# A change to a kernel

A Trainium2 kernel in raw Bass. Each change is traced through the code before it is run; then its result is given, and at the end why.

## The inputs

From the reference program:

~~~python
D_MODEL = 1024
BATCH = 1
SEQ = 256
DEPTH = 2
HEAD_DIM = 64
FOX_HEADS = 4
SB_HEADS = 4
MLA_HEADS = 4
MLA_Q_RANK = 256
MLA_KV_RANK = 128
MLA_NOPE_DIM = 64
MLA_ROPE_DIM = 32
MLA_V_DIM = 128
ROPE_THETA = 10000.0
BLOCK_Q = 128
FOX_W = FOX_HEADS * HEAD_DIM
SB_W = SB_HEADS * HEAD_DIM
MLA_W = MLA_HEADS * MLA_V_DIM
MIX_W = FOX_W + SB_W + MLA_W
IN_SPLITS = (FOX_W, FOX_W, FOX_W, FOX_HEADS, SB_W, SB_W, SB_W, MLA_Q_RANK, MLA_KV_RANK, MLA_ROPE_DIM)
IN_W = sum(IN_SPLITS)
PEER_HEADS = 8
PEER_NKEYS = 128
PEER_EXPERTS = PEER_NKEYS * PEER_NKEYS
PEER_QDIM = 128
PEER_TOPK = 16
TOKEN_CHUNK = 128
PLE_DIM = 256
EPS = 1e-6
kernel_name = "hymba_fox_stickbreak_mla_peer_trunk"
_drawn_inputs = setup_inputs
def setup_inputs(seed: int = 0) -> dict:
    key = jax.random.key(seed)
    ks = jax.random.split(key, 24)
    f32 = jnp.float32
    def normal(k, shape, scale):
        return jax.random.normal(k, shape, f32) * scale
    def gain(k, shape):
        return 1.0 + 0.02 * jax.random.normal(k, shape, f32)
    return {
        "x": normal(ks[0], (BATCH, SEQ, D_MODEL), 1.0),
        "p": normal(ks[1], (DEPTH, BATCH, SEQ, PLE_DIM), 1.0),
        "positions": jnp.broadcast_to(jnp.arange(SEQ, dtype=jnp.int32), (BATCH, SEQ)),
        "norm_mix_g": gain(ks[2], (DEPTH, D_MODEL)),
        "w_in": normal(ks[3], (DEPTH, D_MODEL, IN_W), D_MODEL ** -0.5),
        "b_forget": jax.random.uniform(ks[4], (DEPTH, FOX_HEADS), f32, 1.0, 5.0),
        "mla_q_norm_g": gain(ks[5], (DEPTH, MLA_Q_RANK)),
        "w_uq": normal(ks[6], (DEPTH, MLA_Q_RANK, MLA_HEADS * (MLA_NOPE_DIM + MLA_ROPE_DIM)), MLA_Q_RANK ** -0.5),
        "mla_kv_norm_g": gain(ks[7], (DEPTH, MLA_KV_RANK)),
        "w_ukv": normal(ks[8], (DEPTH, MLA_KV_RANK, MLA_HEADS * (MLA_NOPE_DIM + MLA_V_DIM)), MLA_KV_RANK ** -0.5),
        "mix_out_norm_g": gain(ks[9], (DEPTH, MIX_W)),
        "w_o": normal(ks[10], (DEPTH, MIX_W, D_MODEL), MIX_W ** -0.5),
        "norm_ffn_g": gain(ks[11], (DEPTH, D_MODEL)),
        "peer_w_query": normal(ks[12], (DEPTH, D_MODEL, PEER_HEADS * PEER_QDIM), D_MODEL ** -0.5),
        "peer_sub_keys": normal(ks[13], (DEPTH, PEER_HEADS, 2, PEER_NKEYS, PEER_QDIM // 2), (PEER_QDIM // 2) ** -0.5),
        "peer_u": normal(ks[14], (DEPTH, PEER_EXPERTS, D_MODEL), D_MODEL ** -0.5),
        "peer_v": normal(ks[15], (DEPTH, PEER_EXPERTS, D_MODEL), PEER_HEADS ** -0.5),
        "w_ple": normal(ks[16], (DEPTH, PLE_DIM, D_MODEL), PLE_DIM ** -0.5),
        "ple_norm_g": gain(ks[17], (DEPTH, D_MODEL)),
        "w_ple_gate": normal(ks[18], (DEPTH, D_MODEL, D_MODEL), D_MODEL ** -0.5),
        "final_norm_g": gain(ks[19], (D_MODEL,)),
    }
def setup_inputs(seed=0):
    import zlib
    import numpy as np
    out = dict(_drawn_inputs(seed))
    spreads = {}
    factors = {'mla_q_norm_g': 2.987, 'ple_norm_g': 24.427, 'final_norm_g': 8.086}
    for name, (base, spread) in spreads.items():
        noise = np.random.default_rng([zlib.crc32(name.encode()), seed]).standard_normal(out[name].shape)
        drawn = base * np.exp(spread * noise) if base else spread * noise
        out[name] = __import__('jax').numpy.asarray(drawn.astype(out[name].dtype))
    for name, factor in factors.items():
        out[name] = (out[name] * factor).astype(out[name].dtype)
    return out
~~~

## The kernel

This version passes the check below. Parts that the changes do not touch are left out, as marked.

~~~python
from contextlib import ExitStack
import numpy as np
import concourse.bass as bass
from concourse import mybir
ALU = mybir.AluOpType
ACT = mybir.ActivationFunctionType
AX_X = mybir.AxisListType.X
F32 = mybir.dt.float32
I32 = mybir.dt.int32
U32 = mybir.dt.uint32
P = 128
D = 1024
KT = D // P
SEQ, TILES, DEPTH = 256, 2, 2
STEPS = DEPTH * TILES
HEADS, HD = 4, 64
NOPE, ROPE, VD = 64, 32, 128
QK = NOPE + ROPE
QR, KVR = 256, 128
FOX_SCALE, MLA_SCALE = HD ** -0.5, QK ** -0.5
IN_W = 3 * 256 + 4 + 3 * 256 + QR + KVR + ROPE
EPS = 1e-6
PH, NKEY, TOPK = 8, 128, 16
EXPERTS = NKEY * NKEY
PAIRS = PH * TOPK
RING = 8
WRING, WSLOT = 3, 2048
HELD = KT // 2 + 1
KEPT = WRING
OUT_HELD = KT // 2 - 1
NEG = -1e30
HALF = ROPE // 2
C_ID, C_LE, C_GT, C_STRICT, C_LATER, C_BLOCK, C_FREQ, C_IOTA, C_ONE = 0, 128, 256, 384, 512, 640, 704, 720, 736
C_W = 737
HALF_P, HALF_D = P // 2, D // 2
TILES_PE = [(0, 0), (1, 1), (1, 0), (0, 1)]
COPIES = len(TILES_PE)
G_MIX, G_Q, G_KV, G_OUT, G_PLE, G_W = 0, 8, 10, 11, 19, 27
IN_LOADS = [("in", k) for k in range(KT)]
REST_LOADS = [("out", k) for k in range(OUT_HELD)]
EMBED_LOADS = [("gate", k) for k in range(KT // 2)]
CHUNKS, CHUNK_HEADS = 4, PH // 4
CHUNK_PAIRS = CHUNK_HEADS * TOPK
def layer_tile(s):
    return s // TILES, s % TILES
def weight_order():
    order = [(kind, k, 0) for kind, k in REST_LOADS] + [("ple", 0, 0)]
    for w in range(STEPS):
        if w >= 1:
            order += [(kind, k, w - 1) for kind, k in EMBED_LOADS
                      if w < STEPS - 1 or k < KEPT]
        if w + 1 < STEPS:
            order += [(kind, k, w + 1) for kind, k in (IN_LOADS if w >= 1 else []) + REST_LOADS]
    return order
SLAB = 2.4
FRONT = [5] + [SLAB] * KT
LEAVE = [2, 2, 3]
HOPS = [2, 2, 2, 3, 3, 4, 4, 4, 3, 2.5, 2, 2, 1.5, 1.5]
REST = HOPS + [SLAB] * (KT // 2) + [5] + [SLAB] * (KT // 2) + [3]
CHOOSE = [2.3] * 6
EMBED = [3] + [SLAB] * 4
def window_turns(w):
    turns = CHOOSE * (CHUNKS - 1) if w == 0 else EMBED
    if w + 1 < STEPS:
        return turns + (FRONT + LEAVE if w >= 1 else []) + REST + CHOOSE * CHUNKS + [2]
    return turns + [2, 2, 96]
def gate_heads(s, c):
    if s == 0:
        return slice(c * CHUNK_HEADS, (c + 1) * CHUNK_HEADS)
    return slice(0, PH) if c == CHUNKS - 1 else None
class Shares:
    def __init__(self, stream, step):
        self.stream, self.step, self.turns, self.n, self.sent = stream, step, window_turns(step), 0, 0
    def __call__(self):
        self.n += 1
        assert self.n <= len(self.turns)
        a, b = self.sent, round(PAIRS * sum(self.turns[:self.n]) / sum(self.turns))
        if self.n < len(self.turns):
            b = max(a, b - self.stream.behind)
        self.sent = b
        self.stream(self.step, a, b)
class Stream:
    def __init__(self, body, behind=0):
        self.body, self.behind = body, behind
    def __call__(self, step, a, b):
        for k in range(a, b):
            self.body(step, k)
def walk(stream, parts):
    def nothing():
        pass
    ahead = parts["ahead"]
    parts["front"](0, ahead)
    parts["leave"](0, ahead)
    parts["rest"](0, ahead)
    parts["choose"](0, 0, ahead)
    parts["leave"](1, nothing)
    for w in range(STEPS):
        parts["begin"](w)
        turn = Shares(stream, w)
        if w == 0:
            for c in range(1, CHUNKS):
                parts["choose"](0, c, turn)
        if w >= 1:
            parts["lift"](w - 1)
            parts["embed"](w - 1, turn)
        if w + 1 < STEPS:
            if w >= 1:
                parts["front"](w + 1, turn)
                parts["leave"](w + 1, turn)
            parts["rest"](w + 1, turn)
            for c in range(CHUNKS):
                parts["choose"](w + 1, c, turn)
        else:
            turn()
            parts["finish"](0)
            turn()
            parts["lift"](w)
        assert turn.n == len(turn.turns) - 1
        turn()
    parts["begin"](STEPS)
    parts["embed"](STEPS - 1, nothing)
    parts["finish"](1)
def trunk(nc, x, p_t, pos, gains, forget_b, ffn_g, final_g, w_in, w_latent, w_out, w_query, keys,
          rows, w_ple, w_gate, consts, out):
    with ExitStack() as ctx:
        def sb(name, shape, dt=F32):
            return ctx.enter_context(nc.sbuf_tensor(name, shape, dt))
        def sem(name):
            return ctx.enter_context(nc.semaphore(name))
        ring = sb("ring", [P, RING, 2 * D])
        wring = sb("wring", [P, WRING, WSLOT])
        h = sb("h", [P, TILES, D])
        hT = sb("hT", [P, KT, P])
        y = sb("y", [P, D])
        xc = sb("xc", [P, 2, D])
        wa = sb("wa", [P, 2048])
        wb = sb("wb", [P, 2048])
        cst = sb("cst", [P, C_W])
        gn = sb("gn", [P, DEPTH, G_W])
        fb = sb("fb", [P, DEPTH, HEADS])
        row_gain = sb("row_gain", [P, D])
        held = sb("held", [P, HELD, WSLOT])
        held_latent = sb("held_latent", [P, 6 * 256])
        held_keys = sb("held_keys", [P, PH * NKEY])
        lifts = sb("lifts", [P, TILES, D])
# ... lines 146 to 160 left out
        FT = sb("FT", [P, SEQ])
        peak = sb("peak", [P, 2, HEADS])
        den = sb("den", [P, 2, HEADS])
        ffn_r = sb("ffn_r", [P, 2])
        ssq = sb("ssq", [P, 3])
        inv = sb("inv", [P, 4, 3])
# ... lines 167 to 170 left out
        gate = sb("gate", [P, 2, PAIRS])
        ids = sb("ids", [P, 2, PAIRS], I32)
        table_spare = sb("table_spare", [P, 1])
        pre = sb("pre", [P, RING])
        gel = sb("gel", [P, RING])
        act_w = sb("act_w", [P, RING])
        diag = sb("diag", [P, RING, HALF_P])
        acc = ctx.enter_context(nc.psum_tensor("acc", [P, 2, 512], F32))
        bank = [ctx.enter_context(nc.psum_tensor(f"bank{i}", [P, 512], F32)) for i in range(6)]
        ident = cst[:, C_ID:C_ID + P]
# ... lines 181 to 186 left out
        block_id = cst[:, C_BLOCK:C_BLOCK + HALF_P]
# ... lines 188 to 206 left out
        best_i = part_i[:, 1]
        pT = (lifts[:, 1, 0:2 * SEQ].rearrange("p (a s) -> p a s", a=2), kTf[:])
        hT_next = xc[:, 1, :].rearrange("p (k c) -> p k c", k=KT)
        queryT = y[:, :].rearrange("p (h c) -> p h c", h=PH)
        def rows_of(r):
            return slice(r * HALF_P, (r + 1) * HALF_P)
        def cols_of(c):
            return slice(c * HALF_D, (c + 1) * HALF_D)
        def score(hp):
            hd, half = divmod(hp, 2)
            return bank[4 * half + hd // 4][:, hd % 4 * P:hd % 4 * P + P]
# ... lines 218 to 223 left out
        row_gain_in = sem("row_gain_in")
        held_in = [sem(f"held_in{i}") for i in range(HELD)]
        lift_read = sem("lift_read")
# ... lines 227 to 236 left out
        row_used = sem("row_used")
# ... lines 238 to 240 left out
        dve_done = sem("dve_done")
        act_done = sem("act_done")
# ... lines 243 to 247 left out
        hT_ready = sem("hT_ready")
# ... lines 249 to 288 left out
        gate_half = sem("gate_half")
        sig_ready = sem("sig_ready")
        result_ready = sem("result_ready")
        stored = sem("stored")
        def leave_banks(s):
            return (bank[2], bank[3]) if s == 1 else (bank[0], bank[1])
        def out_banks(s):
            b = ((1, 3), (4, 0), (5, 2)) if s == 0 else ((2, 3), (4, 5), (0, 1))
            return [([bank[i] for i in pair], slab) for pair, slab in zip(b, (0, 1, 3))]
        order = weight_order()
        block = ctx.enter_context(nc.Block())
        def wait_products(eng, kind, s, last=KT):
            eng.wait_ge(weight_used, 1 + max(n for n, (a, k, b) in enumerate(order) if (a, b) == (kind, s) and k <= last))
        def front_banks(s):
            return [acc[:, 0, :], acc[:, 1, :], acc[:, 0, :], acc[:, 1, :]] if s == 1 else [b[:, :] for b in bank[2:6]]
        def waiter(eng):
            seen = {}
            def next_of(s, n=1):
                seen[s.name] = seen.get(s.name, 0) + n
                eng.wait_ge(s, seen[s.name])
            return next_of
        @block.sync
        def _(sp):
            def load(dst, src, s):
                sp.dma_start(dst, src).then_inc(s, 16)
            load(h[:, 0, :], x[0:P, :], x_in[0])
            load(cst[:], consts, consts_in)
# ... lines 316 to 331 left out
            def slab(i):
                return held[:, i, :].rearrange("p (a n) -> p a n", a=2)
            def load_p(l):
                load(pT[l], p_t[l * 2 * P:(l + 1) * 2 * P, :].rearrange("(a p) s -> p a s", p=P), pT_in[l])
            for n, (kind, k, s) in enumerate(order):
# ... lines 337 to 358 left out
                if (kind, k, s) == ("gate", 2, STEPS - 2):
                    sp.wait_ge(query_ready, 2 * STEPS)
                    load_p(1)
                    load(slab(0), source["ple"](l, 0), held_in[0])
# ... lines 363 to 366 left out
                else:
                    dst = wring[:, n % WRING, 0:src.shape[1]]
                sp.dma_start(dst, src).then_inc(weight_in[n % WRING], 16)
                if n == WRING - 1:
                    load(row_gain[:], ffn_g[0].partition_broadcast(P), row_gain_in)
            sp.wait_ge(ids_ready, CHUNKS * STEPS)
            load(row_gain[:], final_g.partition_broadcast(P), row_gain_in)
            for t in range(TILES):
                for c in range(2):
                    sp.wait_ge(result_ready, 2 * t + c + 1)
                    cols = slice(c * 512, (c + 1) * 512)
                    sp.dma_start(out[t * P:(t + 1) * P, cols], (y, wa[:, D:])[t][:, cols]).then_inc(stored, 16)
            sp.wait_ge(stored, 16 * 2 * TILES)
        @block.gpsimd
        def _(pool):
            for n in range(STEPS * PAIRS):
                w, k = divmod(n, PAIRS)
                if k % CHUNK_PAIRS == 0:
                    pool.wait_ge(ids_ready, n // CHUNK_PAIRS + 1)
                if n < RING:
                    pool.wait_ge(slab_used, n + 1)
                else:
                    pool.wait_ge(row_used, n - RING + 1)
                pool.indirect_dma_start(
                    out=ring[:, n % RING, :], out_offset=None, in_=rows,
                    in_offset=bass.IndirectOffsetOnAxis(ap=ids[:, w % 2, k:k + 1], axis=0),
                ).then_inc(row_in[n % RING], 16)
        @block.tensor
        def _(pe):
            next_of = waiter(pe)
            used = [0]
            def weights(ahead_by=0):
                n = used[0] + ahead_by
                pe.wait_ge(weight_in[n % WRING], 16 * (n // WRING + 1))
                return wring[:, n % WRING, :]
            def release(last):
                used[0] += 1
                last.then_inc(weight_used, 1)
            def experts(step, k):
                n = step * PAIRS + k
                j = n % RING
                pe.wait_ge(diag_ready, n + 1)
                for r, c in TILES_PE:
                    last = pe.matmul(acc[rows_of(c), r, :], diag[rows_of(r), j, :], ring[rows_of(r), j, D:][:, cols_of(c)],
                                     start=False, stop=True, skip_group_check=True)
                last.then_inc(row_used, 1)
            def begin(w):
                if w == STEPS:
                    return
                if w >= 1:
                    pe.wait_ge(acc_read, COPIES * w)
                else:
                    next_of(heads_ready, 2)
                for r, c in TILES_PE:
                    pe.matmul(acc[rows_of(c), r, :], block_id[rows_of(r), :], h[rows_of(r), w % 2, cols_of(c)],
                              start=True, stop=True, skip_group_check=True)
            def turn_half(src, half):
                for k in range(half * KT // 2, (half + 1) * KT // 2):
                    last = pe.transpose(bank[half][:, k % 4 * P:k % 4 * P + P], src[:, k * P:(k + 1) * P], ident)
                last.then_inc(turned, 1)
            def turn_rows(src):
                for half in range(2):
                    turn_half(src, half)
# ... lines 430 to 456 left out
            def turn_probs(s, src):
                l, t = layer_tile(s)
                next_of(probs_ready, HEADS)
                for kt in range(t + 1):
                    for hd in range(HEADS):
                        last = pe.transpose(bank[2 + kt][:, hd * P:(hd + 1) * P], src[:, hd, kt * P:(kt + 1) * P], ident)
                last.then_inc(probs_turned, 1)
            def weigh(s, dst, src, v, width):
                l, t = layer_tile(s)
                for hd in range(HEADS):
                    for kt in range(t + 1):
                        last = pe.matmul(dst[:, hd * width:(hd + 1) * width], src[:, kt, hd * P:(hd + 1) * P],
                                         v(kt, hd), start=(kt == 0), stop=(kt == t))
                last.then_inc(attended, 1)
# ... lines 471 to 528 left out
            def turn_group(g):
                next_of(group_in)
                for k in (2 * g, 2 * g + 1):
                    last = pe.transpose(bank[5][:, k * P:(k + 1) * P], y[:, k * P:(k + 1) * P], ident)
                last.then_inc(group_turned, 1)
# ... lines 534 to 666 left out
            def products(l, t, w, b):
                for c in range(2):
                    for k in range(2):
                        last = pe.matmul(b[c][:, :], pT[l][:, k, t * P:(t + 1) * P],
                                         w[:, k * D + c * 512:k * D + c * 512 + 512], start=(k == 0), stop=(k == 1))
                return last
            def choose(s, c, turn):
                if (s, c) == (0, 1):
                    next_of(latT_ready)
                    next_of(cum_copied)
                    pe.wait_ge(pT_in[0], 16)
                    products(0, 0, weights(), bank[2:4]).then_inc(lift_made, 1)
                elif (s, c) == (0, 3):
                    next_of(lift_copied, 2)
                    release(products(0, 1, weights(), bank[2:4]))
                for _ in CHOOSE:
                    turn()
            def lift(s):
                l, t = layer_tile(s)
                if l == 0:
                    return
                if s == STEPS - 2:
                    next_of(held_in[0], 16)
                    pe.wait_ge(pT_in[1], 16)
                if s == STEPS - 1:
                    pe.wait_ge(lift_read, 2)
                products(l, t, held[:, 0, :], bank[4:6])
            def embed(s, turn):
                l, t = layer_tile(s)
                for half in range(2):
                    pe.wait_ge(acc_read, COPIES * s + COPIES // 2 * (half + 1))
                    turn_half(h[:, t, :], half)
                turn()
                def gate(c, k, w):
                    for a in range(2):
                        last = pe.matmul(bank[2 + c][:, :], hT[:, 2 * k + a, :],
                                         w[:, a * D + c * 512:a * D + c * 512 + 512],
                                         start=(k == 0 and a == 0), stop=(k == KT // 2 - 1 and a == 1))
                    return last
                if s < STEPS - 1:
                    for k in range(KT // 2):
                        if k % (KT // 4) == 0:
                            next_of(hT_ready)
                        kept = l == DEPTH - 1 and k >= KEPT
                        if kept:
                            next_of(held_in[1], 16)
                        w = held[:, 1, :] if kept else weights()
                        last = gate(0, k, w)
                        if k == KT // 2 - 1:
                            last.then_inc(gate_half, 1)
                        last = gate(1, k, w)
                        if kept:
                            last.then_inc(gate_half, 1)
                        else:
                            release(last)
                        turn()
                    return
                for c in range(2):
                    for k in range(KT // 2):
                        if c == 0 and k % (KT // 4) == 0:
                            next_of(hT_ready)
                        w = wring[:, (len(order) - KEPT + k) % WRING, :] if k < KEPT else held[:, 1, :]
                        last = gate(c, k, w)
                    last.then_inc(gate_half, 1)
            walk(Stream(experts, 2), {"front": front, "leave": leave, "rest": rest, "choose": choose, "embed": embed, "lift": lift,
                                       "begin": begin, "finish": lambda t: None, "ahead": ahead})
        @block.scalar
        def _(act):
            next_of = waiter(act)
            def experts(step, k):
                n = step * PAIRS + k
                j = n % RING
                act.wait_ge(dotted, n + 1)
                act.activation(gel[:, j:j + 1], pre[:, j:j + 1], ACT.Gelu).then_inc(gelued, 1)
                act.wait_ge(gelued, n + 1)
                act.activation(act_w[:, j:j + 1], gate[:, step % 2, k:k + 1], ACT.Copy,
                               scale=gel[:, j:j + 1]).then_inc(weighted, 1)
                act.wait_ge(weighted, n + 1)
                act.activation(diag[:, j, :], block_id, ACT.Copy, scale=act_w[:, j:j + 1]).then_inc(diag_ready, 1)
            class GatedStream(Stream):
                def __call__(self, step, a, b):
                    if b > a:
                        act.wait_ge(gate_ready, CHUNKS + step if step else -(-b // CHUNK_PAIRS))
                    Stream.__call__(self, step, a, b)
            def exps(s, src, slot, scale):
                l, t = layer_tile(s)
                next_of(peak_ready)
                for hd in range(HEADS):
                    act.activation(src[:, hd, 0:(t + 1) * P], src[:, hd, 0:(t + 1) * P], ACT.Exp,
                                   bias=peak[:, slot, hd:hd + 1], scale=scale,
                                   accum_out=den[:, slot, hd:hd + 1]).then_inc(probs_ready, 1)
            def copy_probsT(s):
                l, t = layer_tile(s)
                next_of(probs_turned)
                for kt in range(t + 1):
                    act.activation(probsT[:, kt, :], bank[2 + kt][:, :], ACT.Copy).then_inc(probsT_ready, 1)
            def copy_heads(s):
                l, t = layer_tile(s)
# ... lines 765 to 774 left out
            def ahead():
                n = ahead_turn[0]
                ahead_turn[0] += 1
                if n == 1:
                    act.wait_ge(angles_ready, 2)
                    act.activation(sin[:], ang[:], ACT.Sin).then_inc(trig_ready, 1)
                    act.activation(cos[:], turns_n[:], ACT.Sin).then_inc(trig_ready, 1)
                if n == 22:
                    next_of(ahead_heads)
                    copy_heads(1)
            def front(s, turn):
                for _ in FRONT:
                    turn()
# ... lines 788 to 859 left out
            def choose(s, c, turn):
# ... lines 861 to 869 left out
                if (s, c) in ((0, 1), (0, 3)):
# ... lines 871 to 874 left out
                    for half in range(2):
                        act.activation(lifts[:, c // 2, half * 512:(half + 1) * 512], bank[2 + half][:, :],
                                       ACT.Copy).then_inc(lift_copied, 1)
            def begin(w):
                if w == 0:
                    act.activation(table_spare[:], ident[:, 0:1], ACT.Gelu).then_inc(act_done, 1)
                    next_of(act_done)
            def embed(s, turn):
                for _ in EMBED:
                    turn()
                act.activation(table_spare[:], ident[:, 0:1], ACT.Sigmoid).then_inc(act_done, 1)
                next_of(act_done)
                next_of(ple_r)
                for c in range(2):
                    if c == 0 or s >= STEPS - 2:
                        next_of(gate_half)
                    else:
                        wait_products(act, "gate", s)
                    act.activation(gate_s[:, c * 512:(c + 1) * 512], bank[2 + c][:, :], ACT.Sigmoid,
                                   scale=inv[:, 1, 0:1]).then_inc(sig_ready, 1)
            walk(GatedStream(experts, 1), {"front": front, "leave": leave, "rest": rest, "choose": choose, "embed": embed, "lift": lambda s: None,
                          "begin": begin, "finish": lambda t: None, "ahead": ahead})
        @block.vector
        def _(dve):
            next_of = waiter(dve)
            def link(ins):
                ins.then_inc(dve_done, 1)
                next_of(dve_done)
            def experts(step, k):
                n = step * PAIRS + k
                j = n % RING
                dve.wait_ge(row_in[j], (n // RING + 1) * 16)
                u = ring[:, j, 0:D]
                dve.tensor_tensor_reduce(out=u, in0=u, in1=xc[:, step % 2, :], scale=1.0, scalar=0.0,
                                         op0=ALU.mult, op1=ALU.add, accum_out=pre[:, j:j + 1]).then_inc(dotted, 1)
            def rsqrt(sizes, done=dve_done):
                n = len(sizes)
                v, g, a, b = (inv[:, i, 0:n] for i in range(4))
                for i, size in enumerate(sizes):
                    link(dve.tensor_scalar(inv[:, 0, i:i + 1], ssq[:, i:i + 1], 1.0 / size, EPS, ALU.mult, ALU.add))
                link(dve.tensor_scalar(g.bitcast(U32), v.bitcast(U32), 1, None, ALU.logical_shift_right))
                link(dve.tensor_scalar(g.bitcast(I32), g.bitcast(I32), -1.0, float(0x5f3759df), ALU.mult, ALU.add))
                for i in range(3):
                    link(dve.tensor_tensor(a, g, v, ALU.mult))
                    link(dve.scalar_tensor_tensor(out=b, in0=a, scalar=-0.5, in1=g, op0=ALU.mult, op1=ALU.mult))
                    last = dve.scalar_tensor_tensor(out=g, in0=b, scalar=1.5, in1=g, op0=ALU.add, op1=ALU.mult)
                    s = done if i == 2 else dve_done
                    last.then_inc(s, 1)
                    next_of(s)
            def squares(src, i, junk):
                link(dve.tensor_tensor_reduce(out=junk, in0=src, in1=src, scale=1.0, scalar=0.0,
                                              op0=ALU.mult, op1=ALU.add, accum_out=ssq[:, i:i + 1]))
            def norm_rows(src):
                squares(src, 0, y[:, :])
                rsqrt([D])
                dve.tensor_scalar(y[:, :], src, inv[:, 1, 0:1], None, ALU.mult).then_inc(normed, 1)
            def copy_hT(gain, hT=hT):
                for c in range(2):
                    next_of(turned)
                    src = bank[c][:, :].rearrange("p (k c) -> p k c", k=4)
                    if gain is None:
                        ins = dve.tensor_copy(hT[:, 4 * c:4 * c + 4, :], src)
                    else:
                        g = gain[:, 4 * c:4 * c + 4].unsqueeze(2).broadcast_to([P, 4, P])
                        ins = dve.tensor_tensor(hT[:, 4 * c:4 * c + 4, :], src, g, ALU.mult)
                    ins.then_inc(hT_ready, 1)
# ... lines 941 to 957 left out
            def copy_group(g, l):
                k = 2 * g
                next_of(group_turned)
                gain = gn[:, l, G_OUT + k:G_OUT + k + 2].unsqueeze(2).broadcast_to([P, 2, P])
                dve.tensor_tensor(hT[:, k:k + 2, :], bank[5][:, k * P:(k + 2) * P].rearrange("p (k c) -> p k c", k=2),
                                  gain, ALU.mult).then_inc(group_hT, 1)
            def normalised(dst, src, slot, width):
                next_of(probs_ready, HEADS)
                link(dve.reciprocal(den[:, slot, :], den[:, slot, :]))
                dve.tensor_tensor(dst, src.rearrange("p (h c) -> p h c", h=HEADS),
                                  den[:, slot, :].unsqueeze(2).broadcast_to([P, HEADS, width]),
                                  ALU.mult).then_inc(group_in, 1)
# ... lines 970 to 1005 left out
            def ahead():
                n = ahead_turn[0]
                ahead_turn[0] += 1
                if n == 1:
                    dve.wait_ge(small_in, 32)
                    angles()
                    dve.wait_ge(x_in[1], 16)
                    norm_rows(h[:, 1, :])
                if n == 4:
                    copy_hT(gn[:, 0, G_MIX:G_MIX + KT], hT_next)
# ... lines 1016 to 1224 left out
            def begin(w):
                if w == 0:
                    return
                dve.wait_ge(row_used, w * PAIRS)
                for c in range(2):
                    for r in range(2):
                        dve.tensor_copy(h[rows_of(r), (w - 1) % 2, cols_of(c)], acc[rows_of(c), r, :]).then_inc(acc_read, 1)
                dve.wait_ge(acc_read, COPIES * w)
            def embed(s, turn):
                l, t = layer_tile(s)
                turn()
                copy_hT(gn[:, l, G_PLE:G_PLE + KT])
                squares(h[:, t, :], 0, wa[:, 0:D])
                rsqrt([D], ple_r)
                for _ in EMBED[1:]:
                    turn()
                for c in range(2):
                    next_of(sig_ready)
                    g = gate_s[:, c * 512:(c + 1) * 512]
                    part = h[:, t, c * 512:(c + 1) * 512]
                    if l == 0:
                        if c == 0:
                            next_of(lift_copied, 2)
                        made = lifts[:, t, c * 512:(c + 1) * 512]
                    else:
                        made = bank[4 + c][:, :]
                    link(dve.tensor_tensor(g, g, made, ALU.mult))
                    ins = dve.tensor_tensor(part, part, g, ALU.add)
                    if s == STEPS - 2:
                        ins.then_inc(lift_read, 1)
                        next_of(lift_read)
                    else:
                        link(ins)
                    if l == DEPTH - 1:
                        squares(part, 1 + c, wa[:, c * 512:(c + 1) * 512])
            def finish(t):
                link(dve.tensor_tensor(ssq[:, 0:1], ssq[:, 1:2], ssq[:, 2:3], ALU.add))
                rsqrt([D])
                if t == 0:
                    next_of(row_gain_in, 16)
                for c in range(2):
                    cols = slice(c * 512, (c + 1) * 512)
                    dve.scalar_tensor_tensor(out=(y, wa[:, D:])[t][:, cols], in0=h[:, t, cols], scalar=inv[:, 1, 0:1],
                                             in1=row_gain[:, cols], op0=ALU.mult, op1=ALU.mult).then_inc(result_ready, 1)
            walk(Stream(experts), {"front": front, "leave": leave, "rest": rest, "choose": choose, "embed": embed, "lift": lambda s: None,
                                        "begin": begin, "finish": finish, "ahead": ahead})
def constants():
    c = np.zeros((P, C_W), np.float32)
    i = np.arange(P)
    c[:, C_ID:C_ID + P] = np.eye(P)
    c[:, C_LE:C_LE + P] = i[:, None] <= i[None, :]
    c[:, C_GT:C_GT + P] = i[:, None] > i[None, :]
    c[:, C_ONE] = 1.0
    c[:, C_STRICT:C_STRICT + P] = i[:, None] < i[None, :]
    c[:, C_LATER:C_LATER + P] = np.where(i[:, None] < i[None, :], 0.0, NEG)
    c[:, C_FREQ:C_FREQ + HALF] = np.float32(10000.0) ** (-np.arange(HALF, dtype=np.float32) / np.float32(HALF))
    c[:, C_IOTA:C_IOTA + TOPK] = np.arange(TOPK)
    c[:, C_BLOCK:C_BLOCK + HALF_P] = np.tile(np.eye(HALF_P), (2, 1))
    return c
def kernel(x, p, positions, norm_mix_g, w_in, b_forget, mla_q_norm_g, w_uq, mla_kv_norm_g, w_ukv,
# ... lines 1285 to 1288 left out
    def slabs(g):
        g = np.asarray(g)
        return g.reshape(DEPTH, -1, P)
    gains = np.concatenate([slabs(norm_mix_g), slabs(mla_q_norm_g), slabs(mla_kv_norm_g),
                            slabs(mix_out_norm_g), slabs(ple_norm_g)], axis=1)
# ... lines 1294 to 1314 left out
    for name, a in arrays.items():
        a = np.ascontiguousarray(a)
        feed["in_" + name] = a
        aps[name] = nc.dram_tensor("in_" + name, a.shape, mybir.dt.from_np(a.dtype), kind="ExternalInput").ap()
    out = nc.dram_tensor("out", (SEQ, D), F32, kind="ExternalOutput").ap()
# ... lines 1320 to 1323 left out
~~~

## The check

Each version is built for the chip and then run in the instruction-level simulator with its race detector on. The run must end, and the outputs must be finite and agree with the reference within bounds. A version can fail by a data race, a semaphore race, a deadlock, NaN or inf, wrong values, a read of memory that it has not written, or a refusal by the build. The simulator fills memory that was never written with NaN and refuses most reads of bytes that still belong to an earlier tile.

## Change 1, to the kernel above

~~~diff
--- before.py
+++ after.py
@@ -29,6 +29,8 @@
 KEPT = WRING
 OUT_HELD = KT // 2 - 1
 NEG = -1e30
+TAIL = 8
+WHOLE = PAIRS - 2 * TAIL
 HALF = ROPE // 2
 C_ID, C_LE, C_GT, C_STRICT, C_LATER, C_BLOCK, C_FREQ, C_IOTA, C_ONE = 0, 128, 256, 384, 512, 640, 704, 720, 736
 C_W = 737
@@ -74,7 +76,8 @@
     def __call__(self):
         self.n += 1
         assert self.n <= len(self.turns)
-        a, b = self.sent, round(PAIRS * sum(self.turns[:self.n]) / sum(self.turns))
+        total = PAIRS - TAIL if self.step == STEPS - 1 else PAIRS
+        a, b = self.sent, round(total * sum(self.turns[:self.n]) / sum(self.turns))
         if self.n < len(self.turns):
             b = max(a, b - self.stream.behind)
         self.sent = b
@@ -117,9 +120,7 @@
             parts["lift"](w)
         assert turn.n == len(turn.turns) - 1
         turn()
-    parts["begin"](STEPS)
-    parts["embed"](STEPS - 1, nothing)
-    parts["finish"](1)
+    parts["tail"](lambda i: stream(STEPS - 1, PAIRS - TAIL + i, PAIRS - TAIL + i + 1))
 def trunk(nc, x, p_t, pos, gains, forget_b, ffn_g, final_g, w_in, w_latent, w_out, w_query, keys,
           rows, w_ple, w_gate, consts, out):
     with ExitStack() as ctx:
@@ -207,6 +208,14 @@
         best_i = part_i[:, 1]
         pT = (lifts[:, 1, 0:2 * SEQ].rearrange("p (a s) -> p a s", a=2), kTf[:])
         hT_next = xc[:, 1, :].rearrange("p (k c) -> p k c", k=KT)
+        xc_tail = (xc[:, 0, :], lifts[:, 0, :])
+        gain_tail = lifts[:, 1, 0:512]
+        h_tail = wa[:, 0:1024].rearrange("p (r n) -> p r n", r=2)
+        result_tail = wa[:, 1024:2048].rearrange("p (r n) -> p r n", r=2)
+        sig_tail = wb[:, 0:1024].rearrange("p (r n) -> p r n", r=2)
+        turned_tail = ((bank[0][:, 0:256], bank[0][:, 256:512]), (bank[1][:, 0:256], acc[:, 0, 0:256]))
+        ids_tail = ids[:, 0, 0:2 * TAIL]
+        gate_tail = gate[:, 0, 0:2 * TAIL]
         queryT = y[:, :].rearrange("p (h c) -> p h c", h=PH)
         def rows_of(r):
             return slice(r * HALF_P, (r + 1) * HALF_P)
@@ -289,6 +298,20 @@
         gate_half = sem("gate_half")
         sig_ready = sem("sig_ready")
         result_ready = sem("result_ready")
+        ids_tail_ready = sem("ids_tail_ready")
+        gate_tail_ready = sem("gate_tail_ready")
+        xc_tail_ready = sem("xc_tail_ready")
+        gain_tail_in = sem("gain_tail_in")
+        tail_copied = sem("tail_copied")
+        tail_turned = sem("tail_turned")
+        tail_hT = sem("tail_hT")
+        tail_squares = sem("tail_squares")
+        tail_total = sem("tail_total")
+        tail_r = sem("tail_r")
+        tail_gated = sem("tail_gated")
+        tail_sig = sem("tail_sig")
+        tail_scaled = sem("tail_scaled")
+        tail_result = sem("tail_result")
         stored = sem("stored")
         def leave_banks(s):
             return (bank[2], bank[3]) if s == 1 else (bank[0], bank[1])
@@ -371,12 +394,15 @@
                     load(row_gain[:], ffn_g[0].partition_broadcast(P), row_gain_in)
             sp.wait_ge(ids_ready, CHUNKS * STEPS)
             load(row_gain[:], final_g.partition_broadcast(P), row_gain_in)
-            for t in range(TILES):
-                for c in range(2):
-                    sp.wait_ge(result_ready, 2 * t + c + 1)
-                    cols = slice(c * 512, (c + 1) * 512)
-                    sp.dma_start(out[t * P:(t + 1) * P, cols], (y, wa[:, D:])[t][:, cols]).then_inc(stored, 16)
-            sp.wait_ge(stored, 16 * 2 * TILES)
+            for c in range(2):
+                load(gain_tail[rows_of(c), :], final_g[cols_of(c)].partition_broadcast(HALF_P), gain_tail_in)
+            for c in range(2):
+                sp.wait_ge(result_ready, c + 1)
+                sp.dma_start(out[0:P, cols_of(c)], y[:, cols_of(c)]).then_inc(stored, 16)
+            sp.wait_ge(tail_result, 1)
+            for c in range(2):
+                sp.dma_start(out[P + HALF_P:2 * P, cols_of(c)], result_tail[rows_of(c), 1, :]).then_inc(stored, 16)
+            sp.wait_ge(stored, 16 * 2 * 3)
         @block.gpsimd
         def _(pool):
             for n in range(STEPS * PAIRS):
@@ -387,9 +413,13 @@
                     pool.wait_ge(slab_used, n + 1)
                 else:
                     pool.wait_ge(row_used, n - RING + 1)
+                index = ids[:, w % 2, k:k + 1]
+                if w == STEPS - 1 and k >= WHOLE:
+                    pool.wait_ge(ids_tail_ready, 4)
+                    index = ids_tail[:, k - WHOLE:k - WHOLE + 1]
                 pool.indirect_dma_start(
                     out=ring[:, n % RING, :], out_offset=None, in_=rows,
-                    in_offset=bass.IndirectOffsetOnAxis(ap=ids[:, w % 2, k:k + 1], axis=0),
+                    in_offset=bass.IndirectOffsetOnAxis(ap=index, axis=0),
                 ).then_inc(row_in[n % RING], 16)
         @block.tensor
         def _(pe):
@@ -406,13 +436,18 @@
                 n = step * PAIRS + k
                 j = n % RING
                 pe.wait_ge(diag_ready, n + 1)
+                if step == STEPS - 1 and k >= WHOLE:
+                    r = (k - WHOLE) // TAIL
+                    for c in range(2):
+                        last = pe.matmul(acc[rows_of(c), r, :], diag[:, j, :], ring[:, j, D:][:, cols_of(c)],
+                                         start=False, stop=True, skip_group_check=True)
+                    last.then_inc(row_used, 1)
+                    return
                 for r, c in TILES_PE:
                     last = pe.matmul(acc[rows_of(c), r, :], diag[rows_of(r), j, :], ring[rows_of(r), j, D:][:, cols_of(c)],
                                      start=False, stop=True, skip_group_check=True)
                 last.then_inc(row_used, 1)
             def begin(w):
-                if w == STEPS:
-                    return
                 if w >= 1:
                     pe.wait_ge(acc_read, COPIES * w)
                 else:
@@ -688,9 +723,17 @@
                 if s == STEPS - 2:
                     next_of(held_in[0], 16)
                     pe.wait_ge(pT_in[1], 16)
-                if s == STEPS - 1:
-                    pe.wait_ge(lift_read, 2)
-                products(l, t, held[:, 0, :], bank[4:6])
+                if s < STEPS - 1:
+                    products(l, t, held[:, 0, :], bank[4:6])
+                    return
+                pe.wait_ge(lift_read, 2)
+                for r in range(2):
+                    tokens = slice(t * P + r * HALF_P, t * P + (r + 1) * HALF_P)
+                    for k in range(2):
+                        for c in range(2):
+                            pe.matmul(bank[4 + r][rows_of(c), :], pT[l][:, k, tokens],
+                                      held[:, 0, :][:, k * D + c * 512:k * D + c * 512 + 512],
+                                      start=(k == 0), stop=(k == 1), skip_group_check=True)
             def embed(s, turn):
                 l, t = layer_tile(s)
                 for half in range(2):
@@ -703,33 +746,64 @@
                                          w[:, a * D + c * 512:a * D + c * 512 + 512],
                                          start=(k == 0 and a == 0), stop=(k == KT // 2 - 1 and a == 1))
                     return last
-                if s < STEPS - 1:
-                    for k in range(KT // 2):
-                        if k % (KT // 4) == 0:
-                            next_of(hT_ready)
-                        kept = l == DEPTH - 1 and k >= KEPT
-                        if kept:
-                            next_of(held_in[1], 16)
-                        w = held[:, 1, :] if kept else weights()
-                        last = gate(0, k, w)
-                        if k == KT // 2 - 1:
-                            last.then_inc(gate_half, 1)
-                        last = gate(1, k, w)
-                        if kept:
-                            last.then_inc(gate_half, 1)
-                        else:
-                            release(last)
-                        turn()
-                    return
-                for c in range(2):
-                    for k in range(KT // 2):
-                        if c == 0 and k % (KT // 4) == 0:
-                            next_of(hT_ready)
-                        w = wring[:, (len(order) - KEPT + k) % WRING, :] if k < KEPT else held[:, 1, :]
-                        last = gate(c, k, w)
-                    last.then_inc(gate_half, 1)
+                for k in range(KT // 2):
+                    if k % (KT // 4) == 0:
+                        next_of(hT_ready)
+                    kept = l == DEPTH - 1 and k >= KEPT
+                    if kept:
+                        next_of(held_in[1], 16)
+                    w = held[:, 1, :] if kept else weights()
+                    last = gate(0, k, w)
+                    if k == KT // 2 - 1:
+                        last.then_inc(gate_half, 1)
+                    last = gate(1, k, w)
+                    if kept:
+                        last.then_inc(gate_half, 1)
+                    else:
+                        release(last)
+                    turn()
+            def tail(row):
+                def turn_tail(r):
+                    for j in range(KT // 2):
+                        pe.wait_ge(tail_copied, 2 * r + 1 + j // 2)
+                        half, i = divmod(j, 2)
+                        last = pe.transpose(turned_tail[r][half][:, i * P:(i + 1) * P], h_tail[:, r, j * P:(j + 1) * P], ident)
+                        if j == KT // 2 - 1 or r and i:
+                            last.then_inc(tail_turned, 1)
+                def totals(dst, n, count):
+                    pe.wait_ge(tail_squares, count)
+                    for c in range(2):
+                        last = pe.matmul(dst[rows_of(c), :], block_id, ssq[:, 0:n], start=True, stop=True,
+                                         skip_group_check=True)
+                    last.then_inc(tail_total, 1)
+                def gates(r, first, end):
+                    for i in range(first, end):
+                        c_k, j = divmod((0, 4, 1, 5, 2, 6, 3, 7)[i], KT // 2)
+                        pe.wait_ge(tail_hT, 2 * r + 1 + j // 2)
+                        slab, a = divmod(c_k * (KT // 2) + j, 2)
+                        w = wring[:, (len(order) - KEPT + slab) % WRING, :] if slab < KEPT else held[:, 1, :]
+                        for c in range(2):
+                            last = pe.matmul(bank[2 + r][rows_of(c), :],
+                                             hT[:, 4 * r + j, c_k * HALF_P:(c_k + 1) * HALF_P],
+                                             w[:, a * D + c * 512:a * D + c * 512 + 512],
+                                             start=(i == 0), stop=(i == KT - 1), skip_group_check=True)
+                    if end == KT:
+                        last.then_inc(tail_gated, 1)
+                row(0)
+                row(1)
+                turn_tail(0)
+                row(2)
+                totals(bank[1][:, 0:1], 1, 1)
+                row(3)
+                for i in range(4):
+                    gates(0, 2 * i, 2 * i + 2)
+                    row(4 + i)
+                turn_tail(1)
+                totals(bank[0][:, 0:1], 1, 2)
+                gates(1, 0, KT)
+                totals(bank[0][:, 2:4], 2, 4)
             walk(Stream(experts, 2), {"front": front, "leave": leave, "rest": rest, "choose": choose, "embed": embed, "lift": lift,
-                                       "begin": begin, "finish": lambda t: None, "ahead": ahead})
+                                       "begin": begin, "finish": lambda t: None, "ahead": ahead, "tail": tail})
         @block.scalar
         def _(act):
             next_of = waiter(act)
@@ -739,7 +813,11 @@
                 act.wait_ge(dotted, n + 1)
                 act.activation(gel[:, j:j + 1], pre[:, j:j + 1], ACT.Gelu).then_inc(gelued, 1)
                 act.wait_ge(gelued, n + 1)
-                act.activation(act_w[:, j:j + 1], gate[:, step % 2, k:k + 1], ACT.Copy,
+                g = gate[:, step % 2, k:k + 1]
+                if step == STEPS - 1 and k >= WHOLE:
+                    act.wait_ge(gate_tail_ready, 4)
+                    g = gate_tail[:, k - WHOLE:k - WHOLE + 1]
+                act.activation(act_w[:, j:j + 1], g, ACT.Copy,
                                scale=gel[:, j:j + 1]).then_inc(weighted, 1)
                 act.wait_ge(weighted, n + 1)
                 act.activation(diag[:, j, :], block_id, ACT.Copy, scale=act_w[:, j:j + 1]).then_inc(diag_ready, 1)
@@ -892,8 +970,27 @@
                         wait_products(act, "gate", s)
                     act.activation(gate_s[:, c * 512:(c + 1) * 512], bank[2 + c][:, :], ACT.Sigmoid,
                                    scale=inv[:, 1, 0:1]).then_inc(sig_ready, 1)
-            walk(GatedStream(experts, 1), {"front": front, "leave": leave, "rest": rest, "choose": choose, "embed": embed, "lift": lambda s: None,
-                          "begin": begin, "finish": lambda t: None, "ahead": ahead})
+            def lift(s):
+                if s == STEPS - 1:
+                    for r in range(2):
+                        act.activation(xc_tail[1][rows_of(r), :], xc[rows_of(1), 1, :], ACT.Copy).then_inc(xc_tail_ready, 1)
+            def tail(row):
+                for i in range(TAIL):
+                    row(i)
+                act.activation(table_spare[:], ident[:, 0:1], ACT.Sigmoid).then_inc(act_done, 1)
+                next_of(act_done)
+                for r in range(2):
+                    act.wait_ge(tail_r, r + 1)
+                    act.wait_ge(tail_gated, r + 1)
+                    act.activation(sig_tail[:, r, :], bank[2 + r][:, :], ACT.Sigmoid,
+                                   scale=ffn_r[:, r:r + 1]).then_inc(tail_sig, 1)
+                act.wait_ge(tail_scaled, 1)
+                act.activation(result_tail[:, 0, :], sig_tail[:, 0, :], ACT.Copy, scale=inv[:, 1, 0:1]).then_inc(act_done, 1)
+                next_of(act_done)
+                for c in range(2):
+                    act.dma_start(out[P:P + HALF_P, cols_of(c)], result_tail[rows_of(c), 0, :]).then_inc(stored, 16)
+            walk(GatedStream(experts, 1), {"front": front, "leave": leave, "rest": rest, "choose": choose, "embed": embed, "lift": lift,
+                          "begin": begin, "finish": lambda t: None, "ahead": ahead, "tail": tail})
         @block.vector
         def _(dve):
             next_of = waiter(dve)
@@ -905,9 +1002,14 @@
                 j = n % RING
                 dve.wait_ge(row_in[j], (n // RING + 1) * 16)
                 u = ring[:, j, 0:D]
-                dve.tensor_tensor_reduce(out=u, in0=u, in1=xc[:, step % 2, :], scale=1.0, scalar=0.0,
+                x = xc[:, step % 2, :]
+                if step == STEPS - 1 and k >= WHOLE:
+                    r = (k - WHOLE) // TAIL
+                    dve.wait_ge(xc_tail_ready, 4)
+                    x = xc_tail[r]
+                dve.tensor_tensor_reduce(out=u, in0=u, in1=x, scale=1.0, scalar=0.0,
                                          op0=ALU.mult, op1=ALU.add, accum_out=pre[:, j:j + 1]).then_inc(dotted, 1)
-            def rsqrt(sizes, done=dve_done):
+            def rsqrt(sizes, done=dve_done, ssq=ssq):
                 n = len(sizes)
                 v, g, a, b = (inv[:, i, 0:n] for i in range(4))
                 for i, size in enumerate(sizes):
@@ -1257,17 +1359,79 @@
                         link(ins)
                     if l == DEPTH - 1:
                         squares(part, 1 + c, wa[:, c * 512:(c + 1) * 512])
+            def lift(s):
+                if s < STEPS - 1:
+                    return
+                for r in range(2):
+                    for i in range(2):
+                        dve.tensor_copy(ids_tail[rows_of(i), r * TAIL:(r + 1) * TAIL],
+                                        ids[rows_of(r), 1, WHOLE + i:PAIRS:2]).then_inc(ids_tail_ready, 1)
+                        dve.tensor_copy(gate_tail[rows_of(i), r * TAIL:(r + 1) * TAIL],
+                                        gate[rows_of(r), 1, WHOLE + i:PAIRS:2]).then_inc(gate_tail_ready, 1)
+                for i in range(2):
+                    dve.tensor_copy(xc_tail[0][rows_of(i), :], xc[rows_of(0), 1, :]).then_inc(xc_tail_ready, 1)
+            def tail(row):
+                def copy(r):
+                    dve.wait_ge(row_used, STEPS * PAIRS - TAIL * (1 - r))
+                    for half in range(2):
+                        cols = slice(half * 256, (half + 1) * 256)
+                        dve.tensor_copy(h_tail[:, r, cols], acc[:, r, cols]).then_inc(tail_copied, 1)
+                    dve.wait_ge(tail_copied, 2 * r + 2)
+                    tail_square(r, 0)
+                def tail_square(r, i):
+                    dve.tensor_tensor_reduce(out=wb[:, 1024:1536], in0=h_tail[:, r, :], in1=h_tail[:, r, :], scale=1.0,
+                                             scalar=0.0, op0=ALU.mult, op1=ALU.add,
+                                             accum_out=ssq[:, i:i + 1]).then_inc(tail_squares, 1)
+                    next_of(tail_squares)
+                def gains(r):
+                    gain = gn[:, 1, G_PLE:G_PLE + KT].rearrange("p (c j) -> p j c", c=2)
+                    for half in range(2):
+                        if r or half == 0:
+                            next_of(tail_turned)
+                        js = slice(2 * half, 2 * half + 2)
+                        src = turned_tail[r][half].rearrange("p (j c n) -> p j c n", j=2, c=2)
+                        dst = hT[:, 4 * r + 2 * half:4 * r + 2 * half + 2, :].rearrange("p j (c n) -> p j c n", c=2)
+                        dve.tensor_tensor(dst, src, gain[:, js, :].unsqueeze(3).broadcast_to([P, 2, 2, HALF_P]),
+                                          ALU.mult).then_inc(tail_hT, 1)
+                def keep_r(r):
+                    next_of(tail_total)
+                    rsqrt([D], ssq=bank[1 - r])
+                    dve.tensor_copy(ffn_r[:, r:r + 1], inv[:, 1, 0:1]).then_inc(tail_r, 1)
+                def add(r):
+                    next_of(tail_sig)
+                    link(dve.tensor_tensor(sig_tail[:, r, :], sig_tail[:, r, :], bank[4 + r][:, :], ALU.mult))
+                    link(dve.tensor_tensor(h_tail[:, r, :], h_tail[:, r, :], sig_tail[:, r, :], ALU.add))
+                    tail_square(r, r)
+                row(0)
+                row(1)
+                copy(0)
+                row(2)
+                gains(0)
+                row(3)
+                keep_r(0)
+                for i in range(4, TAIL):
+                    row(i)
+                copy(1)
+                gains(1)
+                keep_r(1)
+                add(0)
+                dve.wait_ge(gain_tail_in, 32)
+                link(dve.tensor_tensor(sig_tail[:, 0, :], h_tail[:, 0, :], gain_tail, ALU.mult))
+                add(1)
+                next_of(tail_total)
+                rsqrt([D, D], done=tail_scaled, ssq=bank[0][:, 2:4])
+                dve.scalar_tensor_tensor(out=result_tail[:, 1, :], in0=h_tail[:, 1, :], scalar=inv[:, 1, 1:2],
+                                         in1=gain_tail, op0=ALU.mult, op1=ALU.mult).then_inc(tail_result, 1)
             def finish(t):
                 link(dve.tensor_tensor(ssq[:, 0:1], ssq[:, 1:2], ssq[:, 2:3], ALU.add))
                 rsqrt([D])
-                if t == 0:
-                    next_of(row_gain_in, 16)
+                next_of(row_gain_in, 16)
                 for c in range(2):
                     cols = slice(c * 512, (c + 1) * 512)
-                    dve.scalar_tensor_tensor(out=(y, wa[:, D:])[t][:, cols], in0=h[:, t, cols], scalar=inv[:, 1, 0:1],
+                    dve.scalar_tensor_tensor(out=y[:, cols], in0=h[:, t, cols], scalar=inv[:, 1, 0:1],
                                              in1=row_gain[:, cols], op0=ALU.mult, op1=ALU.mult).then_inc(result_ready, 1)
-            walk(Stream(experts), {"front": front, "leave": leave, "rest": rest, "choose": choose, "embed": embed, "lift": lambda s: None,
-                                        "begin": begin, "finish": finish, "ahead": ahead})
+            walk(Stream(experts), {"front": front, "leave": leave, "rest": rest, "choose": choose, "embed": embed, "lift": lift,
+                                        "begin": begin, "finish": finish, "ahead": ahead, "tail": tail})
 def constants():
     c = np.zeros((P, C_W), np.float32)
     i = np.arange(P)
~~~

### Trace

1. Hunks in order.
 - Constants: `TAIL = 8`, `WHOLE = 112`.
 - `Shares`: the last step's total is 120 instead of 128.
 - `walk`: `begin(4)`, `embed(3)`, `finish(1)` give way to `tail(row)`, with `row(i)` = expert 120+i of step 3.
 - Aliases: `xc_tail` (`xc[:,0]`, `lifts[:,0]`), `gain_tail` (`lifts[:,1,0:512]`), `h_tail` and `result_tail` (`wa`), `sig_tail` (`wb`), `turned_tail` (bank 0, bank 1, acc bank 0), `ids_tail`, `gate_tail` (slot 0).
 - Fourteen semaphores.
 - Sync: two gain loads, four of the six stores, final count 96.
 - Pool: indices for k >= 112 come from `ids_tail`.
 - PE: full-K expert matmuls, `lift(3)` into banks 4+r by column half, `embed` loses its last branch, new `tail`.
 - ACT: `gate_tail`, `lift`, `tail` with two DMAs.
 - DVE: `xc_tail`, `rsqrt(ssq=)`, `lift`, `tail`, `finish` for tile 0 only.

2. Shares. Step 3 has turns 5 (EMBED, sum 12.6) + [2, 2, 96], total 112.6. After seven turns, round(120*16.6/112.6) = 18. The eighth turn sends up to 120. `assert turn.n == len(turn.turns) - 1` sees 7 = 8-1. Experts 112..119 lie in the last turn, after `parts["lift"](w)`, on every engine, and 120..127 come from `tail`. All 128 are sent once.

3. Expert meaning. `ids_tail[rows_of(i), r*8+m]` takes `ids[rows_of(r), 1, 112+i+2m]`, and `gate_tail` uses the same slices. For m=0: partitions 0..63 hold pair 112, 64..127 pair 113, both for tokens of half r. `xc_tail[0]` holds tokens 0..63 twice, `xc_tail[1]` tokens 64..127 twice. With `block_id` = two stacked identities, `diag[:, j, :]` [128,64] sums both pairs into `acc[rows_of(c), r, :]`. That is the layout of `begin`: partition half = column half c, bank = token half r. The sum stays right.

4. Who owns the recycled slots? Step 2 used `ids[:,0]`, `gate[:,0]`, `xc[:,0]`. DVE's `begin(3)` waits `row_used` 384, so gathers, ACT reads and dots of step 2 are finished before DVE's `lift(3)`. Pool waits `ids_tail_ready` 4 (four DVE copies), ACT `gate_tail_ready` 4, DVE `xc_tail_ready` 4 (two ACT, two DVE; the wait needs all four, so no subset can meet it). Does Pool block the copies? At k=112 Pool stops with k<=111 issued; DVE's `lift` comes after its eighteenth expert. No cycle.

5. `lifts[:,0]` was last read by DVE in `embed(0)` (window 1) in the printed lines. ACT's write in window 3 follows its `dotted` waits of window 2, issued by DVE after that linked read. `lifts[:,1]` is read in `embed(1)` (window 2, linked); SP waits `ids_ready` 16, whose last increments belong to choose(3,3), later in that window. The lines incrementing `ids_ready` are left out. Printed reads close before it.

6. ACT reads `xc[rows_of(1),1,:]` in `lift(3)`: it has passed `gate_ready` and `dotted` for step 3, so those bytes are in use by then. Copies across partitions start at 0 or 64 and keep 64 partitions, with one input each.

7. PE `lift(3)`: `pe.wait_ge(lift_read, 2)` follows DVE's reads of banks 4 and 5 in `embed(2)`. For k=0, c=0 and 1 start separate partition halves of bank 4+r; k=1 adds. The two c outputs occupy different quadrants, so neither start clears the other's bits: the Trainium skill's PSUM page puts the clearing at bank × written quadrants. No increment is attached, but DVE's `add(r)` waits `tail_sig`, which follows `tail_gated` from a later matmul, and the TensorE page states that matmuls complete in program order.

8. Tail interleave, by hand. DVE: rows 0,1, then `copy(0)` waits `row_used` 512-8 = 504, i.e. k<=119. PE reaches that before `row(0)`. PE does rows 0,1, then `turn_tail(0)` waits `tail_copied` 1 and 2, both from `copy(0)`. DVE row 2 needs its gather, freed by k=114. PE row 2, then `totals` waits `tail_squares` 1, already made. DVE `gains(0)` waits `tail_turned` 1. Row 3 on DVE precedes `keep_r(0)`; PE has already issued `tail_total` 1. Gates for r=0 need `tail_hT` 1 and 2, both from `gains(0)`, before DVE row 4. Rows 4..7 then lead to `row_used` 512 and `copy(1)`. No cycle.

9. Do the increment counts match? `if j == KT // 2 - 1 or r and i`: r=0 increments at j=3; r=1 at j=1 and j=3: three. `gains` waits once for r=0 and twice for r=1: three. `tail_hT` reaches 4; the r=1 waits are 3 and 4. `tail_squares`: copy(0), copy(1), add(0), add(1) = 4, matching waits 1, 2, 4. `tail_total` 3 against three `next_of`. `tail_r`, `tail_gated`, `tail_sig` reach 2. Closed.

10. Is `ssq[:,0]` overwritten before PE reads it? copy(1) writes after `keep_r(0)` took total 1; add(0) after `keep_r(1)` took total 2; add(1) writes column 1. The last total reads columns 0:2 at 4. Ordered.

11. Banks. During experts 120..127 PE writes acc bank 1, while `copy(0)` reads acc bank 0. turn_tail(0) writes bank 0; the DVE read waits `tail_turned`, meanwhile PE uses bank 1 for `totals`. `keep_r(0)` reads `bank[1 - 0]` with PE in bank 2 or acc 1. turn_tail(1) overwrites bank 1 only after `tail_copied` 3, past `keep_r(0)`; its j=2,3 go to acc bank 0 while DVE reads bank 1 in `gains(1)` or acc bank 1 in `copy(1)`. `totals` then enters bank 0, whose `gains(0)` reads PE saw through `tail_hT` 2. The last total is in bank 0 columns 2:4, after `keep_r(1)`. ACT reads bank 2 while gates(1) fill bank 3. No overlap of bank and quadrant is found.

12. Gates. k chunk = `c_k*4 + j`; slab, a = divmod by 2: chunk 7 gives slab 3, a=1, from `held[:, 1, :]`; slabs 0..2 use the `wring` slots kept as before. `hT[:, 4*r+j, c_k*64:...]` holds 64 tokens of chunk c_k*4+j, because the transpose puts (c, tok) on the free axis. Gain `(c j) -> j c` agrees. DVE overwrites `hT` after `sig_ready` of embed(2), past PE's reads.

13. Norms. `block_id` [128,64] applied to `ssq` adds the two column halves per token and writes both halves, so /D is right. `ssq=bank[1 - r]` is a PSUM input to `tensor_scalar`, one input, legal. `inv` columns 0 and 1 serve the two token halves: ACT uses column 0 after `tail_scaled` 1, DVE column 1.

14. Scratch: `h_tail` covers `wa[:,0:1024]`, whose last printed user is the linked square in embed(2); `result_tail` is no longer a tile store source. The layout of `gate_s` is left out; its last read in embed(2) is linked too. DVE writes `h_tail` in `add` only after `tail_turned`.

15. Stores: y twice, result half 1 twice by SP, half 0 twice by ACT after `next_of(act_done)`: 6*16 = 96. Rows 128..191 and 192..255 are covered. `gain_tail_in` waits 32, the full count of both loads, as the DMA page demands.

16. Weighing. No certain fault appears. The riskiest new access is turn_tail(1) reusing bank 1 and acc bank 0 after reads; `pe.wait_ge(tail_copied, 2 * r + 1 + j // 2)` closes it. Remaining doubt lies in left-out uses of `wb`, `lifts` and `ffn_r`. The forecast is a pass.

Verdict before the run: it passes the check (chance of passing: 82 in 100).

### Result

The version passed the check. It also gave the right result on a Trainium2 chip.

## Why change 1 passed

A near version failed with a data race:

~~~text
PsumBankConflict: PSUM bank conflict (core 0): DVE READ(bank0) and the earlier PE WRITE(bank0) both use PSUM bank 2, partitions 0-31, and nothing orders them: the earlier instruction is PE instruction #3232 and engine DVE is only synchronized with PE instructions through #3230.
Prior Instruction I-6203 :  PE Matmult wait:S[tail_copied]>=2 out=[dt.float32@bank0_set+384:[[512, 128], [1, 128]]] in=[dt.float32@cst_set:[[737, 128], [1, 128]], dt.float32@wa_set+384:[[2048, 128], [1, 128]]] start_tensor_calc=True stop_tensor_calc=True is_transpose=True tile_size=(128, 128) tile_position=(0, 0)  update:S[tail_turned]++1
[cut]
~~~

From that version to this one:

~~~diff
--- before.py
+++ after.py
@@ -214,4 +214,5 @@
         result_tail = wa[:, 1024:2048].rearrange("p (r n) -> p r n", r=2)
         sig_tail = wb[:, 0:1024].rearrange("p (r n) -> p r n", r=2)
+        turned_tail = ((bank[0][:, 0:256], bank[0][:, 256:512]), (bank[1][:, 0:256], acc[:, 0, 0:256]))
         ids_tail = ids[:, 0, 0:2 * TAIL]
         gate_tail = gate[:, 0, 0:2 * TAIL]
@@ -766,6 +767,7 @@
                     for j in range(KT // 2):
                         pe.wait_ge(tail_copied, 2 * r + 1 + j // 2)
-                        last = pe.transpose(bank[r][:, j * P:(j + 1) * P], h_tail[:, r, j * P:(j + 1) * P], ident)
-                        if j % 2:
+                        half, i = divmod(j, 2)
+                        last = pe.transpose(turned_tail[r][half][:, i * P:(i + 1) * P], h_tail[:, r, j * P:(j + 1) * P], ident)
+                        if j == KT // 2 - 1 or r and i:
                             last.then_inc(tail_turned, 1)
                 def totals(dst, n, count):
@@ -1385,7 +1387,8 @@
                     gain = gn[:, 1, G_PLE:G_PLE + KT].rearrange("p (c j) -> p j c", c=2)
                     for half in range(2):
-                        next_of(tail_turned)
+                        if r or half == 0:
+                            next_of(tail_turned)
                         js = slice(2 * half, 2 * half + 2)
-                        src = bank[r][:, half * 256:(half + 1) * 256].rearrange("p (j c n) -> p j c n", j=2, c=2)
+                        src = turned_tail[r][half].rearrange("p (j c n) -> p j c n", j=2, c=2)
                         dst = hT[:, 4 * r + 2 * half:4 * r + 2 * half + 2, :].rearrange("p j (c n) -> p j c n", c=2)
                         dve.tensor_tensor(dst, src, gain[:, js, :].unsqueeze(3).broadcast_to([P, 2, 2, HALF_P]),
~~~

The weak place is `turn_tail` against `gains`: PE transposes four 128-column blocks per token half while DVE copies them out two at a time. In the near version all four went to `bank[r]`, and `if j % 2` raised `tail_turned` after j=1 and again after j=3. DVE could therefore read blocks 0 and 1 while PE wrote blocks 2 and 3 of the same bank. The message names this pair: a DVE read of bank0, ordered with PE only through #3230, against #3232, whose output `bank0_set+384` is j=3 of r=0. Disjoint columns did not help. The same overlap for r=1 in `bank[1]` is likely, but no message names it.

For r=0, `if j == KT // 2 - 1 or r and i` now increments only at j=3, and `if r or half == 0` waits once. So both DVE reads follow all four transposes. For r=1 the two increments stay, but `turned_tail` puts j=2,3 in acc bank 0, away from the bank 1 that DVE reads. PE's next work after r=0 is in bank 1 or acc bank 1.

The message states that a shared bank and partitions need an order. The Trainium skill's PSUM page agrees: guard by bank × quadrant, not by address.

The trace in hindsight. The forecast was right. Steps 9 and 11 decided it: one increment at j=3 for r=0, and separate banks for r=1.

Step 11 is false in "or acc bank 1 in copy(1)": j=2,3 wait `tail_copied` 2+1+1 = 4, so both copies are over; only j=0,1, at 3, can meet the second copy. Step 14 is false in "no longer a tile store source": `result_tail` feeds four stores.

Step 16 names the `tail_copied` wait; the near version had such a wait too, as its message prints `tail_copied]>=2`, so that wait does not stop the fault there.

Steps 5 and 14 rested on left-out lines for `ids_ready` and `gate_s`; the pass settles those for the check, and the chip run gave right results.

To carry over. When one engine empties a PSUM bank in pieces while TensorE fills it, check that each early increment leaves no later TensorE write in the same bank and quadrants, even in other columns, that nothing orders after the read.
